# A change to a kernel

A Trainium2 kernel in Tile. Each change is traced through the code before it is run; then its result is given, and at the end why.

## The inputs

From the reference program:

~~~python
D_MODEL = 1024
BATCH = 1
SEQ = 512
DEPTH = 2
CTX_LEN = 256
GRID_W = 64
ROPE_THETA = 10000.0
NORM_EPS = 1e-6
QBLOCK = 128
HEAD_DIM = 64
GROUP_W = D_MODEL // 4
MIX_W = 4 * GROUP_W
A_HEADS = GROUP_W // HEAD_DIM
A_KV_HEADS = A_HEADS // 2
SSM_HEAD_DIM = 64
SSM_HEADS = GROUP_W // SSM_HEAD_DIM
SSM_STATE = 128
SSM_GROUPS = 2
SSM_CONV = 3
SSM_CHUNK = 64
SSM_CONV_CH = GROUP_W + 2 * SSM_GROUPS * SSM_STATE
C_HEADS = GROUP_W // HEAD_DIM
C_KV_HEADS = C_HEADS // 2
WINDOW = 128
MLA_HEADS = 4
MLA_V_DIM = GROUP_W // MLA_HEADS
MLA_NOPE = 64
MLA_ROPE = 32
MLA_Q_RANK = 192
MLA_KV_RANK = 128
D_FF = 2816
FFN_CONV = 3
A_COLS = (A_HEADS + 2 * A_KV_HEADS) * HEAD_DIM
B_COLS = GROUP_W + SSM_CONV_CH + 2 * SSM_HEADS
C_COLS = (C_HEADS + 2 * C_KV_HEADS) * HEAD_DIM
D_COLS = MLA_Q_RANK + MLA_KV_RANK + MLA_ROPE
IN_COLS = A_COLS + B_COLS + C_COLS + D_COLS
IN_SPLITS = [A_COLS, A_COLS + B_COLS, A_COLS + B_COLS + C_COLS]
~~~

The reference program's inputs, by name, type and shape:

~~~text
x: float32 [1, 512, 1024]
c: float32 [1, 1024]
ctx: float32 [1, 256, 1024]
c_ctx: float32 [1024]
norm1_w: float32 [2, 1024]
w_mod: float32 [2, 1024, 6144]
b_mod: float32 [2, 6144]
w_in: float32 [2, 1024, 2408]
attn_q_norm: float32 [2, 64]
attn_k_norm: float32 [2, 64]
ssm_conv_w: float32 [2, 768, 3]
ssm_conv_b: float32 [2, 768]
ssm_dt_bias: float32 [2, 2, 4]
ssm_a_log: float32 [2, 2, 4]
ssm_d: float32 [2, 4]
ssm_norm_w: float32 [2, 256]
win_sink: float32 [2, 4]
mla_q_norm: float32 [2, 192]
mla_w_uq: float32 [2, 192, 384]
mla_kv_norm: float32 [2, 128]
mla_w_ukv: float32 [2, 128, 512]
w_out: float32 [2, 1024, 1024]
norm2_w: float32 [2, 1024]
ffn_w_up: float32 [2, 1024, 5632]
ffn_conv_w: float32 [2, 2816, 3]
ffn_conv_b: float32 [2, 2816]
ffn_w_down: float32 [2, 2816, 1024]
final_norm_w: float32 [1024]
~~~

## The kernel

This version passes the check below. Parts that the changes do not touch are left out, as marked.

~~~python
from contextlib import ExitStack
import numpy as np
import concourse.bass as bass
import concourse.tile as tile
from concourse import mybir
from concourse._compat import with_exitstack
F32 = mybir.dt.float32
F32R = mybir.dt.float32r
BF16 = mybir.dt.bfloat16
I32 = mybir.dt.int32
AF = mybir.ActivationFunctionType
ALU = mybir.AluOpType
AX = mybir.AxisListType
D = 1024
SEQ = 512
CTX = 256
TOK = SEQ + CTX
DEPTH = 2
KD = D // 128
D_FF = 2816
NJ = D_FF // 128
HD = 64
GRID_W = 64
THETA = 10000.0
EPS = 1e-6
NEG = -1e30
QS = HD ** -0.5
DS = 96 ** -0.5
GROUPS = (2, 4, 6, 8, 10, 12, 14, 16, 19)
LOOK = 3
AHEAD = 10
NA, NC, NS = 0, 0, 12
WY = 4
WA, WC, WM, WD = 0.3, 0.3, 1.3, 1.0
N_S3 = 41
N_W4 = 16
N_TINY = 27
SD = (1, 3)
E4 = True
STEP = 256
NP1 = 4
WP = 0.6
WQ, DQ = 0, 0
V0, V1, HC = 3, 0, 12
TK = 2
POOLK = (1, 3, 5, 7)
UPS = [(j, i) for j in range(NJ) for i in (1, 0)]
LASTM = 4
HA, HB = 0, 2
H2 = [(slice(0, 256), 0), (slice(256, SEQ), 0)]
LAT = slice(0, SEQ)
CT = slice(SEQ, TOK)
SEG = [LAT, CT]
SEGW = [SEQ, CTX]
LC = [(LAT, 0), (CT, 1)]
PARTS = [
    ("n1", 8), ("n2", 8), ("bmod", 48), ("qn", 1), ("kn", 1), ("scw", 18), ("scb", 6), ("snw", 2),
    ("sd", 2), ("mqn", 2), ("mkn", 1), ("fcw", 66), ("fcb", 22), ("sink", 4), ("dtb", 8), ("alog", 8),
]
POFF = {}
# ... lines 61 to 64 left out
NPAR = _o
CONSTS = [("ident", 128), ("ones", 128), ("sel", 2), ("fnw", 8), ("cosA", 512), ("sinA", 512), ("cosM", 512),
          ("sinM", 512), ("uf", 128), ("ub", 128), ("bones", 128)]
N_CON0 = 266
COFF = {}
_o = 0
for _n, _w in CONSTS:
    COFF[_n] = (_o, _w)
    _o += _w
NCON = _o
SWAP16 = [(i + 16) % 32 for i in range(32)]
SWAP8 = [(i // 16) * 16 + (i + 8) % 16 for i in range(32)]
T_AQ, T_AK, T_CQ, T_CK, T_Z, T_X, T_B, T_C, T_DQ, T_DX, T_DKV = 0, 2, 3, 5, 6, 8, 10, 12, 14, 15, 16
NT_IN = 17
@with_exitstack
def trunk(ctx: ExitStack, tc: tile.TileContext, a, out):
    nc = tc.nc
    pe, act, dve, pool = nc.tensor, nc.scalar, nc.vector, nc.gpsimd
    P1 = ctx.enter_context(tc.tile_pool(name="keep", bufs=1))
    PW = ctx.enter_context(tc.tile_pool(name="work", bufs=2))
    PX = ctx.enter_context(tc.tile_pool(name="spill", bufs=1, space=bass.MemoryType.DRAM))
    xd = PX.tile([128, KD, TOK], F32, name="xd")
    PS = ctx.enter_context(tc.tile_pool(name="ps", bufs=2, space=bass.MemoryType.PSUM))
    def b2(name):
        return PS.tile([128, 1024], F32, tag="b2", name=name, bufs=2)
    def b1(name):
        return PS.tile([128, 512], F32, tag="b1", name=name, bufs=4)
    def acc(name, segs):
        return [b1(name)[:, 0:SEGW[s]] for s in segs]
    def acc2(name, segs):
        t = b2(name)
        return [t[:, SEG[s]] for s in segs]
    def s3(name, dt=F32, shape=(TOK,)):
        n = int(np.prod(shape))
        t = PW.tile([128, TOK], dt, tag="s3", name=name, bufs=N_S3)[:, :n]
        if len(shape) == 2:
            t = t.rearrange("p (a b) -> p a b", b=shape[1])
        elif len(shape) == 3:
            t = t.rearrange("p (a b c) -> p a b c", b=shape[1], c=shape[2])
        return t
    def w4(name, shape=(1024,), dt=F32R):
        n = int(np.prod(shape))
        t = PW.tile([128, 1024], dt, tag="w4", name=name, bufs=N_W4)[:, :n]
        if len(shape) == 2:
            t = t.rearrange("p (a b) -> p a b", b=shape[1])
        elif len(shape) == 3:
            t = t.rearrange("p (a b c) -> p a b c", b=shape[1], c=shape[2])
        return t
    def tiny(name, w=48):
        return PW.tile([128, 48], F32, tag="tiny", name=name, bufs=N_TINY)[:, :w]
    def mm(out, lhsT, rhs, start, stop, **kw):
        pe.matmul(out, lhsT, rhs, start=start, stop=stop, **kw)
    def split(hi, lo, src):
        act.copy(hi, src)
        dve.tensor_tensor(lo, src, hi.bitcast(F32), op=ALU.subtract)
    def psplit(hi, lo, src):
        act.copy(hi, src)
        pool.tensor_tensor(lo, src, hi.bitcast(F32), op=ALU.subtract)
    def run(*streams):
        live = [[g, w, 0.0] for g, w in streams]
        while live:
            s = min(live, key=lambda e: e[2])
            try:
                next(s[0])
                s[2] += 1.0 / s[1]
            except StopIteration:
                live.remove(s)
    def waits(n):
        for _ in range(n):
            yield
    def chain(*gens):
        for g in gens:
            yield from g
    x = []
    def get_x(src, sl=slice(0, TOK), new=True):
        if new:
            x[:] = [s3(f"x{m}") for m in range(KD)]
        for m in range(KD):
            nc.sync.dma_start(x[m][:, sl], src[:, m, sl])
    cT = P1.tile([128, KD, 2], F32, tag="cT", name="cT")
    con = P1.tile([128, NCON], F32, tag="con", name="con")
    par = [P1.tile([128, NPAR], F32, tag=f"par{l}", name=f"par{l}") for l in range(DEPTH)]
    cb = P1.tile([128, 3, 128], BF16, tag="cb", name="cb")
    nc.sync.dma_start(cT, a["cT"])
    nc.sync.dma_start(par[0], a["par"][0])
    nc.sync.dma_start(con[:, :N_CON0], a["con"][:, :N_CON0])
    def C(n):
        o, w = COFF[n]
        return con[:, o:o + w]
    def par_at(l, n, i=0, w=1):
        o, _ = POFF[n]
        return par[l][:, o + i:o + i + w]
    ident, ones, bones = C("ident"), C("ones"), C("bones")
    cact = P1.tile([128, KD, 32], F32, tag="cact", name="cact")
    dve.memset(cact, 0.0)
    act.activation(cact[:, :, 0:2], cT, AF.Silu)
    mod = [P1.tile([128, 2, 48], F32, tag=f"mod{l}", name=f"mod{l}") for l in range(DEPTH)]
    def mod_chunks(l, chs):
        for ch in chs:
            ps = b1("psm")
            for c in range(2):
                for q in range(2):
                    wm = w4("wm", (4, 256), F32)
                    nc.sync.dma_start(wm, a["wmod"][l, 2 * ch + c, q])
                    for g in range(4):
                        mm(ps[32 * g:32 * g + 32, 256 * c:256 * c + 256], cact[:, 4 * q + g, :], wm[:, g, :], q == 0, q == 1,
                           tile_position=(0, 32 * g))
                yield
            row = s3("mrow", F32, (512,))
            act.copy(row, ps)
            for i in range(4):
                mm(ps[:, 2 * i:2 * i + 2], row[:, 128 * i:128 * i + 128], C("sel"), True, True)
            dve.tensor_tensor(
                mod[l][:, :, 4 * ch:4 * ch + 4], ps[:, 0:8].rearrange("p (i t) -> p t i", t=2),
                par_at(l, "bmod", 4 * ch, 4).unsqueeze(1).to_broadcast([128, 2, 4]), op=ALU.add)
            yield
    def mod_pool(l, chs):
        for hc in [2 * ch + c for ch in chs for c in range(2)]:
            accs = s3("macc", F32, (2, 256))
            for q in range(2):
                wm = w4("wm", (4, 256), F32)
                nc.sync.dma_start(wm, a["wmod"][l, hc, q])
                for g in range(4):
                    first = q == 0 and g == 0
# ... lines 189 to 195 left out
            for t in range(2):
                for i in range(2):
                    mm(ps[:, 2 * t + i:2 * t + i + 1], accs[:, t, 128 * i:128 * i + 128], ones[:, 0:1], True, True)
            dve.tensor_tensor(
                mod[l][:, :, 2 * hc:2 * hc + 2], ps[:, 0:4].rearrange("p (t i) -> p t i", i=2),
                par_at(l, "bmod", 2 * hc, 2).unsqueeze(1).to_broadcast([128, 2, 2]), op=ALU.add)
            yield
    def load_w(src, n=KD * 128):
        raw = w4("raw", (1024,), F32)[:, :n]
        nc.sync.dma_start(raw, src)
        hl = (w4("whi")[:, :n], w4("wlo")[:, :n])
        split(*hl, raw)
        return hl
# ... lines 209 to 223 left out
    def rstd_cols(ps, n, w):
        y = tiny("ny", w)
        for _ in rstd_steps(ps, n, w, y):
            pass
        return y
    def bcast(cols, segs, tiles, heads=1):
        for s, ps in zip(segs, tiles):
            for i in range(SEGW[s] // 128):
                for e in range(heads):
                    j = (SEG[s].start // 128 + i) * heads + e
                    n = 128 // heads
                    src, dst = cols[:, j:j + 1].to_broadcast([128, n]), ps[n * e:n * e + n, 128 * i:128 * i + 128]
                    if heads == 1:
                        pe.transpose(dst, src, ident)
                    else:
                        mm(dst, src, ident, True, True, tile_position=(0, n * e))
        return tiles
    def tok_sums(ps, sqs, segs, rhs, w=1):
        for s in segs:
            for j in range(SEG[s].start // 128, SEG[s].stop // 128):
                for i, (sq, r) in enumerate(sqs):
                    mm(ps[:, w * j:w * j + w], sq[:r, 128 * j:128 * j + 128], rhs[:r, :], i == 0, i == len(sqs) - 1)
    class Norm:
        def __init__(self, parts, mods=None, srcs=()):
            self.parts, self.mods, self.srcs, self.ps, self.hls = parts, mods, srcs, None, None
            self.sq, self.hi, self.lo, self.t, self.gens = {}, [], [], {}, []
        def prefetch(self):
            self.hls = [load_w(src) for src in self.srcs]
        def start(self, i, wait=0):
            self.gens.append(self.stats(i, wait))
        def tick(self, n=1):
            for _ in range(n):
                if self.gens and next(self.gens[0], self) is self:
                    self.gens.pop(0)
        def drain(self):
            while self.gens:
                self.tick()
        def square(self, m, sl, eng):
            n = m if m in (0, 7) else 9
            if n == 9:
                sq = s3("sq")
            else:
                if n not in self.sq:
                    self.sq[n] = s3(f"sq{n}")
                sq = self.sq[n]
            act.activation(sq[:, sl], x[m][:, sl], AF.Square)
            if n == 9:
                eng.tensor_tensor(self.sq[0][:, sl], self.sq[0][:, sl], sq[:, sl], op=ALU.add)
# ... lines 272 to 288 left out
        def scales(self, half):
            l, wname, isc, _ = self.mods
            if half == 0:
                self.sct = tiny("msc", 16).rearrange("p (s k) -> p s k", k=8)
            b = 4 * half
            dve.scalar_tensor_tensor(self.sct[:, :, b:b + 4], mod[l][:, :, isc * 8 + b:isc * 8 + b + 4], 1.0,
                                     par_at(l, wname, b, 4).unsqueeze(1).to_broadcast([128, 2, 4]),
                                     op0=ALU.add, op1=ALU.mult)
        def first(self, i, k):
            sl, s = self.parts[i]
            if i == 0 and k % 4 == 0:
                self.scales(k // 4)
            t = s3("ht")[:, :sl.stop - sl.start]
            dve.scalar_tensor_tensor(t, x[k][:, sl], self.sct[:, s, k:k + 1], self.ps[:, sl], op0=ALU.mult, op1=ALU.mult)
            self.t[i, k] = t
# ... lines 304 to 323 left out
    def first_item(norm, tiles, halfway=None):
        def load():
            if norm.hls is None:
                norm.prefetch()
            return norm.hls
# ... lines 329 to 373 left out
        return load, begin, 4
    def gemm(items):
        posts = []
        def step():
            for g in list(posts):
                if next(g, posts) is posts:
                    posts.remove(g)
        w = items[0][0]()
        for i, (_, begin, *late) in enumerate(items):
            late = late[0] if late else 0
            quanta, post = begin(w)
            for q, _ in enumerate(quanta):
                if q == late and i + 1 < len(items):
                    w = items[i + 1][0]()
                step()
                yield
            if next(post, posts) is not posts:
                posts.append(post)
        while posts:
            step()
            yield
# ... lines 395 to 408 left out
    def mixers(l, norm, halfway, mods):
# ... lines 410 to 413 left out
        QW = TOK if wc else SEQ
        def in_tile(t, segs, post, mw=128):
            def begin(hl):
                take, rest = post()
                return dense(take, hl, h, segs, mw, STEP), rest
            return (lambda: load_w(a["win"][l, t]), begin)
        def rope(dst, src, cos, sin, mask, rows=slice(0, 128)):
            sh = s3("rsh")
            dve.stream_shuffle(sh[rows, LAT], src[rows, LAT], mask)
            dve.tensor_tensor(dst[rows, LAT], src[rows, LAT], cos[rows], op=ALU.mult)
            pool.tensor_tensor(sh[rows, LAT], sh[rows, LAT], sin[rows], op=ALU.mult)
            dve.tensor_tensor(dst[rows, LAT], dst[rows, LAT], sh[rows, LAT], op=ALU.add)
        class Half:
            def __init__(self, prep, score, todo, vhl, yf, hh, tok0, sink, ctxq):
                self.__dict__.update(locals())
# ... lines 429 to 481 left out
        def values(hf):
            yp = b1("psy")
            vhl = hf.vhl()
            def pr(i, kt, c0, c1):
                if hf.ctxq:
                    return hf.pb[:, i, kt, c0:c1]
                return hf.pa[i][:, kt, c0:c1] if kt < 4 else hf.pb[:, i, kt - 4, c0:c1]
# ... lines 489 to 495 left out
            t = PW.tile([64, 256], F32, tag="yt", name="yt", bufs=1)
            act.copy(t, yp[64:128, 0:256])
            dve.tensor_tensor(hf.yf()[64 * hf.hh:64 * hf.hh + 64, hf.tok0:hf.tok0 + 256], yp[0:64, 0:256], t, op=ALU.add)
        def attention(halves):
            units = []
            for hf in halves:
                units += [(hf, 0)] if hf.ctxq else [(hf, 0), (hf, 1)]
            got = {}
            n = len(units)
            for i in range(n + LOOK + 1):
                for j in range(i, min(n, i + AHEAD + 1)):
                    units[j][0].prep()
                if i < n:
                    got[i] = scores(*units[i])
                j = i - LOOK - 1
                if j >= 0 and (j + 1 == n or units[j + 1][1] == 0):
                    values(units[j][0])
                j = i - LOOK
                if 0 <= j < n:
                    turn(*units[j], got.pop(j))
                yield
        ALL6 = [(j, j, 0, 256) for j in range(6)]
        CTX2 = [(0, 4, 0, 256), (1, 5, 0, 256)]
        def once(f):
            box = []
            def g():
                if not box:
                    box.append(f())
                return box[0]
            return g
        def gqa(q, k, vt, sinkp, banded, ys):
            kmap = [(0, 256, 0), (512, 256, 256), (256, 256, 512)] if banded else [(0, TOK, 0)]
            cpos = 256 if banded else 512
# ... lines 529 to 532 left out
                def get_kv(r0=r0, kv=kv):
                    kh, kl = s3("kh", F32R), s3("kl", F32R)
                    for s0, n, d0 in kmap:
                        for r in (slice(0, 64), slice(64, 128)):
                            act.copy(kh[r, d0:d0 + n], k[r0, s0:s0 + n])
                        for r in (slice(0, 64), slice(64, 128)):
                            pool.tensor_tensor(kl[r, d0:d0 + n], k[r0, s0:s0 + n], kh[r0, d0:d0 + n].bitcast(F32),
                                              op=ALU.subtract)
                    vhl = s3("vhl", F32R, (6, 128))
                    psplit(vhl[:, :, 0:64], vhl[:, :, 64:128], vt[:, :, 64 * kv:64 * kv + 64])
                    ys.append(s3("yf"))
                    return kh, kl, vhl, ys[-1]
# ... lines 545 to 549 left out
                    def get_q(kv=kv, rh=rh, rl=rl):
                        qh = s3("qh", F32R)
                        act.copy(qh[rh, :QW], q[kv][rh, :QW])
                        pool.tensor_tensor(qh[rl, :QW], q[kv][rh, :QW], qh[rh, :QW].bitcast(F32), op=ALU.subtract)
                        return qh
                    get_q = once(get_q)
                    def prep(get_kv=get_kv, get_q=get_q):
                        get_kv()
                        get_q()
                    def sink(hd=hd):
                        return None if sinkp is None else (sinkp[0][:, hd:hd + 1], sinkp[1][:, hd:hd + 1])
                    def sc_mm(ps, q0, c0, w, masks=(), get_kv=get_kv, get_q=get_q, rh=rh):
                        kh, kl = get_kv()[:2]
                        qh = get_q()
                        qs = slice(q0, q0 + 128)
                        for o in range(0, w, 512):
                            n = min(512, w - o)
                            mm(ps[:, o:o + n], qh[:, qs], kh[:, c0 + o:c0 + o + n], True, False)
                            ms = [m for m in masks if o <= m[1] < o + n]
                            mm(ps[:, o:o + n], qh[rh, qs], kl[rh, c0 + o:c0 + o + n], False, not ms)
                            for i, (mi, mo) in enumerate(ms):
                                mm(ps[:, mo:mo + 128], cb[:, 0, :], cb[:, mi, :], False, i == len(ms) - 1)
                    def vhl(get_kv=get_kv):
                        return get_kv()[2]
                    def yf(get_kv=get_kv):
                        return get_kv()[3]
# ... lines 576 to 600 left out
                        def score(ps, qi, sc_mm=sc_mm):
                            sc_mm(ps, 512 + 128 * qi, cpos, CTX)
# ... lines 603 to 607 left out
            def post():
                sq, qw = s3("sq"), s3("qw")
                def take(s, p):
                    act.activation(sq[:, SEG[s]], p, AF.Square)
                    act.activation(qw[:, SEG[s]], p, AF.Copy, scale=w)
                return take, rest(sq, qw)
            def rest(sq, qw):
                pn = b1("psn")
                tok_sums(pn, [(sq, 128)], segs, bones[:, 0:128:64], 2)
                y = rstd_cols(pn, HD, 12 if len(segs) > 1 else 8)
                rope(dst, qw, C("cosA"), C("sinA"), SWAP16)
                yield
                yield
                rs = bcast(y, segs, acc2("psr", segs), 2)
                dve.tensor_tensor(dst[:, LAT], dst[:, LAT], rs[0], op=ALU.mult)
                if len(segs) > 1:
                    dve.tensor_tensor(dst[:, CT], qw[:, CT], rs[1], op=ALU.mult)
                yield
# ... lines 626 to 633 left out
        def v_item(j, box=[]):
            def load():
                if j == 0:
                    vta.append(s3("vta", F32, (6, 128)))
                    vtc.append(s3("vtc", F32, (6, 128)))
                    box[:] = [(k0, k1, load_w(a["wv"][l][:, 264 * k0:264 * k1], (k1 - k0) * 264))
                              for k0, k1 in ((0, 3), (3, 6), (6, 8))]
            def begin(_):
                pv = b1("psv")
                sl = slice(128 * j, 128 * j + 128)
                def quanta():
                    for k0, k1, hl in box:
                        for k in range(k0, k1):
                            wsl = slice((k - k0) * 264, (k - k0) * 264 + 264)
                            for jj, (hh, wi) in enumerate(((h[0], 0), (h[1], 0), (h[0], 1))):
                                mm(pv[:, 0:264], hh[k][:, sl], hl[wi][:, wsl], k == 0 and jj == 0,
                                   k == KD - 1 and jj == 2)
                        yield
                def post():
                    act.copy(vta[0][:, j, :], pv[:, 0:128])
                    act.copy(vtc[0][:, j, :], pv[:, 128:256])
                    dve.tensor_copy(dtr[:, j, :], pv[:, 256:264])
                    yield
# ... lines 657 to 659 left out
        def c_post(sc, segs, box):
            def post():
                dst = s3("cqk")
                box.append(dst)
                qw = s3("qw", F32, (SEQ,))
                def take(s, p):
                    act.activation(dst[:, CT] if s else qw, p, AF.Copy, scale=sc)
                return take, rest(dst, qw)
            def rest(dst, qw):
                rope(dst, qw, C("cosA"), C("sinA"), SWAP16)
                yield
            return post
# ... lines 672 to 674 left out
        def d_post(box, segs, r, then=None):
            def post():
                box.append(s3("dlow"))
                t = box[-1]
                def take(s, p):
                    act.copy(t[0:r, SEG[s]], p[0:r])
                return take, then() if then else iter(())
            return post
        def norm_split(srcs, n, segs, res):
            W = TOK if len(segs) > 1 else SEQ
# ... lines 685 to 704 left out
        def q_then():
            mqn = tiny("mqn", 2)
            dve.tensor_scalar(mqn, par_at(l, "mqn", 0, 2), DS, None, op0=ALU.mult)
            kr.append(s3("kr"))
            rr = slice(64, 96)
            rope(kr[0], dq[1], C("cosM"), C("sinM"), SWAP8, rr)
            act.copy(kr[0][rr, CT], dq[1][rr, CT])
            yield from norm_split([(dq[0], 128, mqn[:, 0:1]), (dq[1], 64, mqn[0:64, 1:2])], 192, qsegs, d_low)
        ckv = []
        def kv_then():
            yield from norm_split([(dkv[0], 128, par_at(l, "mkn"))], 128, both, ckv)
        d_items = [in_tile(T_DQ, qsegs, d_post(dq, qsegs, 128)), in_tile(T_DX, both, d_post(dq, both, 96, q_then), 96),
                   in_tile(T_DKV, both, d_post(dkv, both, 128, kv_then))]
        zs, xbc = [], []
        hw = tiny("hw", 24)
        dve.tensor_scalar(hw, par_at(l, "scw", 0, 24), 0.5, None, op0=ALU.mult)
        def x_post(i, segs):
            W = TOK if len(segs) > 1 else SEQ
            def post():
                c = s3("cv")
                def take(s, p):
                    b, e, w = SEG[s].start, SEG[s].stop, SEGW[s]
                    act.activation(c[:, b:e], p, AF.Identity, bias=hw[:, 18 + i:19 + i], scale=hw[:, 3 * i + 1:3 * i + 2])
                    dve.scalar_tensor_tensor(c[:, b + 1:e], p[:, 0:w - 1], hw[:, 3 * i:3 * i + 1], c[:, b + 1:e],
                                             op0=ALU.mult, op1=ALU.add)
                    dve.scalar_tensor_tensor(c[:, b:e - 1], p[:, 1:w], hw[:, 3 * i + 2:3 * i + 3], c[:, b:e - 1],
                                             op0=ALU.mult, op1=ALU.add)
                return take, rest(c)
            def rest(c):
                dst, th = s3(f"xbc{i}"), s3("th")
                xbc.append(dst)
                act.activation(th[:, :W], c[:, :W], AF.Tanh)
                dve.scalar_tensor_tensor(dst[:, :W], th[:, :W], 1.0, c[:, :W], op0=ALU.add, op1=ALU.mult)
                yield
            return post
        def z_post():
            zs.append(s3("zs"))
            zh, th = s3("zh"), s3("th")
            def take(s, p):
                act.activation(th[:, SEG[s]], p, AF.Tanh, scale=0.5)
                act.activation(zh[:, SEG[s]], p, AF.Copy, scale=0.5)
            return take, z_rest(zh, th)
        def z_rest(zh, th):
            dve.scalar_tensor_tensor(zs[-1][:, :QW], th[:, :QW], 1.0, zh[:, :QW], op0=ALU.add, op1=ALU.mult)
            yield
        b_items = []
        for i in range(6):
            segs = both if i < 4 else qsegs
            b_items.append(in_tile(T_X + i, segs, x_post(i, segs)))
        b_items += [in_tile(T_Z + i, qsegs, z_post) for i in range(2)]
        y_b = []
        def c8(t):
            return t.rearrange("p (c e) -> p c e", e=8)
        def dch(t):
            return t.rearrange("p (d c h) -> p d c h", d=2, c=6)
        def cdh(t):
            return t.rearrange("p (c d h) -> p d c h", c=6, d=2)
        def col(t, d, c):
            return t[:, 24 * d + 4 * c:24 * d + 4 * c + 4]
        def scan():
            xs, bm, cm = xbc[0:2], xbc[2:4], xbc[4:6]
            v, e_, s_, r_, s2 = (tiny(n) for n in ("dtv", "dte", "dts", "dtp", "dt2"))
            dve.tensor_tensor(c8(v), dtr, par_at(l, "dtb", 0, 8).unsqueeze(1).to_broadcast([128, 6, 8]), op=ALU.add)
            act.activation(e_, v, AF.Abs)
            act.activation(e_, e_, AF.Exp, scale=-1.0)
            dve.tensor_scalar(s_, e_, 2.0, None, op0=ALU.add)
            dve.reciprocal(s_, s_)
            dve.tensor_tensor(s_, s_, e_, op=ALU.mult)
            dve.tensor_tensor(s2, s_, s_, op=ALU.mult)
            dve.tensor_scalar(r_, s2, 1.0 / 17, None, op0=ALU.mult)
            for n in (15, 13, 11, 9, 7, 5, 3):
                dve.scalar_tensor_tensor(r_, r_, 1.0 / n, s2, op0=ALU.add, op1=ALU.mult)
            dve.scalar_tensor_tensor(r_, r_, 1.0, s_, op0=ALU.add, op1=ALU.mult)
            dve.tensor_scalar(v, v, 0.0, None, op0=ALU.max)
            dt, an, dta = tiny("dt"), tiny("an", 8), tiny("dta")
            dve.scalar_tensor_tensor(dt, r_, 2.0, v, op0=ALU.mult, op1=ALU.add)
            act.activation(an, par_at(l, "alog", 0, 8), AF.Exp)
            dve.scalar_tensor_tensor(c8(dta), c8(dt), -1.0, an.unsqueeze(1).to_broadcast([128, 6, 8]),
                                     op0=ALU.mult, op1=ALU.mult)
            cs, tot, wd, dec, dtd = (tiny(n) for n in ("cs", "tot", "wd", "dec", "dtd"))
            ps = b1("pscs")
            for d in range(2):
                mm(ps[:, 24 * d:24 * d + 24], C("uf" if d == 0 else "ub"), c8(dta)[:, :, 4 * d:4 * d + 4], True, True)
            mm(ps[:, 48:96], ones, dta, True, True)
            act.copy(cs, ps[:, 0:48])
            act.copy(dch(tot), cdh(ps[:, 48:96]))
            act.activation(dec, tot, AF.Exp)
            dve.tensor_tensor(tot, tot, cs, op=ALU.subtract)
            act.activation(wd, tot, AF.Exp)
            act.copy(dch(dtd), cdh(dt))
            dve.tensor_tensor(wd, wd, dtd, op=ALU.mult)
            yield
            order = [4, 5, 0, 1, 2, 3]
            seqs = ([4, 5, 0, 1, 2, 3], [5, 4, 3, 2, 1, 0])
            xtk = [s3("xtk", F32, (3, 256)) for _ in range(2)]
            btk = [s3("btk", F32, (3, 256)) for _ in range(2)]
            hin = [s3("hin", F32, (3, 256)) for _ in range(4)]
            def xt(c):
                return xtk[c // 3][:, c % 3, :]
            def bt(c):
                return btk[c // 3][:, c % 3, :]
            def hs(c, d):
                return hin[2 * d + c // 3][:, c % 3, :]
            for c in (4, 5, 0, 3, 1, 2):
                sl = slice(128 * c, 128 * c + 128)
                pt = b1("pxb")
                for i, src in enumerate(xs + bm):
                    pe.transpose(pt[:, 128 * i:128 * i + 128], src[:, sl], ident)
                act.copy(xt(c), pt[:, 0:256])
                act.copy(bt(c), pt[:, 256:512])
                yield
            def heads(t):
                return t.rearrange("p (h q) -> p h q", q=64)
            def wide(t):
                return t.unsqueeze(2).to_broadcast([128, 4, 64])
            def pass_on(i):
                xw = s3("xw", F32, (2, 256))
                for d in range(2):
                    c, nx = seqs[d][i], seqs[d][i + 1]
                    pool.tensor_tensor(heads(xw[:, d]), heads(xt(c)), wide(col(wd, d, c)), op=ALU.mult)
                    ps = b1("pstt")
                    for g in range(2):
                        mm(ps[:, 128 * g:128 * g + 128], bt(c)[:, 128 * g:128 * g + 128], xw[:, d, 128 * g:128 * g + 128],
                           True, True)
                    if i == 0:
                        act.copy(hs(nx, d), ps[:, 0:256])
                    else:
                        pool.tensor_tensor(heads(hs(nx, d)), heads(hs(c, d)), wide(col(dec, d, c)), op=ALU.mult)
                        dve.tensor_tensor(hs(nx, d), hs(nx, d), ps[:, 0:256], op=ALU.add)
            y_b.extend(xs)
            def decays(c):
                if E4:
                    ce, ee = w4("ec", (2, 512), F32), w4("e", (2, 4, 128), F32)
                    ecs, es = [ce[:, 0], ce[:, 1]], [ee[:, 0], ee[:, 1]]
                else:
                    ecs, es = [s3("ec", F32, (512,)) for _ in range(2)], [s3("e", F32, (4, 128)) for _ in range(2)]
                for d in range(2):
                    ps = b1("pscr")
                    for hd in range(4):
                        pe.transpose(ps[:, 128 * hd:128 * hd + 128], col(cs, d, c)[:, hd:hd + 1].to_broadcast([128, 128]),
                                     ident)
                    act.activation(ecs[d], ps, AF.Exp)
                    for hd in range(4):
                        act.activation(es[d][:, hd, :], ps[:, 128 * hd:128 * hd + 128], AF.Relu, scale=-1.0,
                                       bias=col(cs, d, c)[:, hd:hd + 1])
                if E4:
                    act.activation(ee, ee, AF.Exp, scale=-1.0)
                else:
                    for e in es:
                        act.activation(e, e, AF.Exp, scale=-1.0)
                return ecs, es
            def groups(t):
                return t.rearrange("p (g l) -> p g l", l=128).unsqueeze(2).to_broadcast([128, 2, 2, 128])
            def weights(c, ecs, es):
                sl = slice(128 * c, 128 * c + 128)
                psg = b1("psg")
                for g in range(2):
                    mm(psg[:, 128 * g:128 * g + 128], bm[g][:, sl], cm[g][:, sl], True, True)
                gm = s3("gm", F32, (2, 256))
                for d in range(2):
                    tri = C("uf" if d == 0 else "ub").unsqueeze(1).to_broadcast([128, 2, 128])
                    dve.tensor_tensor(gm[:, d].rearrange("p (g l) -> p g l", l=128),
                                      psg[:, 0:256].rearrange("p (g l) -> p g l", l=128), tri, op=ALU.mult)
                    e4 = es[d].rearrange("p (g h) l -> p g h l", h=2)
                    dve.tensor_tensor(e4, e4, groups(gm[:, d]), op=ALU.mult)
                    for g in range(2):
                        e3 = ecs[d][:, 256 * g:256 * g + 256].rearrange("p (h q) -> p h q", q=128)
                        eng = dve if d else pool
                        eng.tensor_tensor(e3, e3, cm[g][:, sl].unsqueeze(1).to_broadcast([128, 2, 128]), op=ALU.mult)
            def outputs(c, ecs, es):
                sl = slice(128 * c, 128 * c + 128)
                yp = [b1("psyb") for _ in range(2)]
                xd_ = s3("xdt", F32, (2, 256))
                for d in range(2):
                    pool.tensor_tensor(heads(xd_[:, d]), heads(xt(c)), wide(col(dtd, d, c)), op=ALU.mult)
                for hd in range(4):
                    r = 64 * (hd % 2)
                    o = yp[hd // 2][r:r + 64, 0:128]
                    offs = [d for d in range(2) if c != (4, 5)[d]]
                    for i, d in enumerate(offs):
                        mm(o, hs(c, d)[:, 64 * hd:64 * hd + 64], ecs[d][:, 128 * hd:128 * hd + 128], i == 0,
                           False, tile_position=(0, r))
                    for d in range(2):
                        mm(o, xd_[:, d, 64 * hd:64 * hd + 64], es[d][:, hd, :], not offs and d == 0, d == 1,
                           tile_position=(0, r))
                for t in range(2):
                    dve.scalar_tensor_tensor(y_b[t][:, sl], xs[t][:, sl], par_at(l, "sd", t), yp[t][:, 0:128],
                                             op0=ALU.mult, op1=ALU.add)
            seq = order if wc else order[2:]
            got = {}
            for i in range(5):
                pass_on(i)
                yield
                if i in SD:
                    got[SD.index(i)] = decays(seq[SD.index(i)])
                    yield
            for i in range(len(seq) + 2):
                if i < len(seq):
                    if i not in got:
                        got[i] = decays(seq[i])
                        yield
                if 0 <= i - 1 < len(seq):
                    weights(seq[i - 1], *got[i - 1])
                    yield
                if i >= 2:
                    outputs(seq[i - 2], *got.pop(i - 2))
                    yield
            sqs = []
            for t in range(2):
                dve.tensor_tensor(y_b[t][:, :QW], y_b[t][:, :QW], zs[t][:, :QW], op=ALU.mult)
                sq = s3("sq")
                act.activation(sq[:, :QW], y_b[t][:, :QW], AF.Square)
                sqs.append((sq, 128))
                yield
            yield
            pn = b1("psn")
            tok_sums(pn, sqs, qsegs, ones[:, 0:1])
            yield
            y = tiny("ny", QW // 128)
            for i, _ in enumerate(rstd_steps(pn, 256, QW // 128, y)):
                if i % 4 == 3:
                    yield
            yield
            rs = bcast(y, qsegs, acc("psr", qsegs))
            yield
            for t in range(2):
                for s, r in zip(qsegs, rs):
                    dve.scalar_tensor_tensor(y_b[t][:, SEG[s]], y_b[t][:, SEG[s]], par_at(l, "snw", t), r, op0=ALU.mult,
                                             op1=ALU.mult)
            yield
        y_d = []
        mla_halves = []
        def mla_prologue():
            wq = [w4("wq", (2, 512)) for _ in range(2)]
            for i, (r, nm) in enumerate(((128, "wuqa"), (64, "wuqb"))):
                wr = w4("raw", (1024,), F32)
                nc.sync.dma_start(wr[:r, :384], a[nm][l])
                split(wq[0][:r, i, :384], wq[1][:r, i, :384], wr[:r, :384])
            wr = w4("raw", (1024,), F32)
            nc.sync.dma_start(wr[:, :512], a["wukv"][l])
            wk = w4("wk", (2, 512))
            split(wk[:, 0], wk[:, 1], wr[:, :512])
# ... lines 947 to 949 left out
            for j in range(6):
                ps = b1("psv")
                sl = slice(128 * j, 128 * j + 128)
                for jj, (hh, wi) in enumerate(((ckh, 0), (ckl, 0), (ckh, 1))):
                    mm(ps[:, 0:256], hh[:, sl], wk[:, wi, 256:512], jj == 0, jj == 2)
                for hd in range(4):
                    split(vd[hd][:, j, 0:64], vd[hd][:, j, 64:128], ps[:, 64 * hd:64 * hd + 64])
                yield
            def up_q(t):
                ps = acc("psq", qsegs)
                for i, r in ((0, 128), (1, 64)):
                    for jj, (wi, lo) in enumerate(((0, 0), (0, 1), (1, 0))):
                        for s, p in zip(qsegs, ps):
                            mm(p, wq[wi][:r, i, 128 * t:128 * t + 128], cqs[i][lo][:r, SEG[s]], i == 0 and jj == 0,
                               i == 1 and jj == 2)
                return ps
# ... lines 966 to 971 left out
            yield
            halves = mla_halves
            for pr in range(2):
                def get_pair(pr=pr):
                    qps = up_q(pr)
                    r = []
                    for hh in range(2):
# ... lines 979 to 981 left out
                        for s, p in zip(qsegs, qps):
                            split(qh_[0:64, SEG[s]], ql_[0:64, SEG[s]], p[rh])
                        q4 = qr[32 * hd:32 * hd + 32, :QW]
                        act.copy(qh_[64:96, :QW], q4)
                        dve.tensor_tensor(ql_[64:96, :QW], q4, qh_[64:96, :QW].bitcast(F32), op=ALU.subtract)
                        r.append([qh_, ql_])
                    kps = acc("psk", both)
                    for jj, (wi, hh) in enumerate(((0, ckh), (0, ckl), (1, ckh))):
                        for s, p in zip(both, kps):
                            mm(p, wk[:, wi, 128 * pr:128 * pr + 128], hh[:, SEG[s]], jj == 0, jj == 2)
# ... lines 992 to 1001 left out
                for hh in range(2):
                    hd = 2 * pr + hh
                    def sc_mm(ps, q0, segs, get_pair=get_pair, hh=hh):
                        qh_, ql_, kh_, kl_ = get_pair()[0][hh]
                        qs = slice(q0, q0 + 128)
                        for jj, (q_, k_) in enumerate(((qh_, kh_), (ql_, kh_), (qh_, kl_))):
                            for o, sl in segs:
                                mm(ps[:, o:o + sl.stop - sl.start], q_[0:96, qs], k_[0:96, sl], jj == 0, jj == 2)
                    def yf(get_pair=get_pair):
                        return get_pair()[1]
                    def vhl(hd=hd):
                        return vd[hd]
                    def no_sink():
                        return None
                    for hb in range(2):
                        def score(ps, qi, hb=hb, sc_mm=sc_mm):
                            sc_mm(ps, 256 * hb + 128 * qi, ((0, LAT), (512, CT)))
                            return TOK, 0
                        halves.append(Half(get_pair, score, ALL6, vhl, yf, hh, 256 * hb, no_sink, False))
                    if wc:
                        def score(ps, qi, sc_mm=sc_mm):
                            sc_mm(ps, 512 + 128 * qi, ((0, CT),))
                        halves.append(Half(get_pair, score, CTX2, vhl, yf, hh, SEQ, no_sink, True))
            yield
        nsink = tiny("nsink", 4)
        dve.tensor_scalar(nsink, par_at(l, "sink", 0, 4), -1.0, None, op0=ALU.mult)
        y_a, y_c = [], []
        run((gemm(a_items + v_items), 1.0))
        def some_mods(n):
            for _ in range(min(n, len(mods))):
                i, hc = mods.pop(0)
                yield from mod_chunks(i, [hc])
        run((gqa(aq, ak, vta[0], None, False, y_a), 1.0), (gemm(c_items), 0.3), (some_mods(NA), WA))
        run((gqa(cq, ck[0], vtc[0], (par_at(l, "sink", 0, 4), nsink), True, y_c), 1.0),
            (gemm(d_items + b_items), 1.5), (some_mods(NC), WC))
        yhi, ylo = [], []
        def y_split(ys):
            for y in ys:
                yhi.append(s3("yhi", F32R))
                ylo.append(s3("ylo", F32R))
                psplit(yhi[-1][:, :QW], ylo[-1][:, :QW], y[:, :QW])
                yield
        def late():
            yield from waits(WY)
            yield from y_split(y_a + y_b + y_c)
        run((chain(scan(), late()), 1.0), (chain(some_mods(NS), mla_prologue(), attention(mla_halves)), WM))
        for y in y_d:
            yhi.append(s3("yhi", F32R))
            ylo.append(s3("ylo", F32R))
            split(yhi[-1][:, :QW], ylo[-1][:, :QW], y[:, :QW])
        get_x(a["xT"] if l == 0 else xd, slice(0, QW))
        norm2 = Norm(LC if wc else H2, (l, "n2", 4, 3), [a["wup"][l, j, i] for j, i in UPS[:3]])
        def out_tile(m, hl, sl, s, tick=False):
            ps = b1("pso")[:, :sl.stop - sl.start]
            for k in range(KD):
                if tick:
                    norm2.tick()
                for j, (wi, hh) in enumerate(((0, yhi), (0, ylo), (1, yhi))):
                    mm(ps, hl[wi][:, k * 128:k * 128 + 128], hh[k][:, sl], k == 0 and j == 0, k == KD - 1 and j == 2)
            dve.scalar_tensor_tensor(x[m][:, sl], ps, mod[l][:, s, 16 + m:17 + m], x[m][:, sl], op0=ALU.mult, op1=ALU.add)
            norm2.square(m, sl, pool)
        hls = {}
        def get_hl(m):
            if m < KD and m not in hls:
                hls[m] = load_w(a["wout"][l, m])
# ... lines 1067 to 1071 left out
        for m in range(LASTM, KD):
            get_hl(m)
        for i, (sl, s) in enumerate(norm2.parts):
            for m in range(LASTM, KD):
                out_tile(m, hls[m], sl, s, i > 0)
# ... lines 1077 to 1081 left out
    def ffn(l, norm, nxt, pool_chs):
        wc = l < DEPTH - 1
        segs = [0, 1] if wc else [0]
        W = TOK if wc else SEQ
        h = (norm.hi, norm.lo)
        def down(us, hls, last):
            for ss in ([[p] for p in nxt.parts] if last else [LC[:len(segs)]]):
                for m in range(KD):
                    if last:
# ... lines 1091 to 1093 left out
                    if last:
                        nxt.tick(TK)
                    for i, u in enumerate(us):
                        for j, (wi, ui) in enumerate(((0, 0), (0, 1), (1, 0))):
                            for (sl, _), p in zip(ss, ps):
                                mm(p, hls[i][wi][:, 128 * m:128 * m + 128], u[ui][:, sl], i == 0 and j == 0,
                                   i == len(us) - 1 and j == 2)
                    for (sl, s), p in zip(ss, ps):
                        dve.scalar_tensor_tensor(x[m][:, sl], p, mod[l][:, s, 40 + m:41 + m], x[m][:, sl],
# ... lines 1103 to 1108 left out
                if last and ss[0][0].start == 0:
                    nxt.start(0, 2)
        us, cs, hls = [], {}, {}
        def gate(j):
            def post():
                c = s3("fc")
                cs[j] = c
                def take(s, p):
                    b, e, w = SEG[s].start, SEG[s].stop, SEGW[s]
                    act.activation(c[:, b:e], p, AF.Identity, bias=par_at(l, "fcb", j),
                                   scale=par_at(l, "fcw", 3 * j + 1))
                    dve.scalar_tensor_tensor(c[:, b + 1:e], p[:, 0:w - 1], par_at(l, "fcw", 3 * j), c[:, b + 1:e],
                                             op0=ALU.mult, op1=ALU.add)
                    dve.scalar_tensor_tensor(c[:, b:e - 1], p[:, 1:w], par_at(l, "fcw", 3 * j + 2), c[:, b:e - 1],
                                             op0=ALU.mult, op1=ALU.add)
                return take, rest(c)
            def rest(c):
                act.activation(c[:, :W], c[:, :W], AF.Silu)
                yield
            return post
        def up(j):
            def post():
                def take(s, p):
                    c = cs[j][:, SEG[s]]
                    dve.tensor_tensor(c, c, p, op=ALU.mult)
                return take, rest()
            def rest():
                c = cs.pop(j)
                u = (s3("uhi", F32R), s3("ulo", F32R))
                split(u[0][:, :W], u[1][:, :W], c[:, :W])
                us.append(u)
                yield
            return post
        def up_item(j, i, post):
            def begin(hl):
                take, rest = post()
                return dense(take, hl, h, segs), rest
            return (lambda: load_w(a["wup"][l, j, i])), begin
        def down_item(j0, j1):
            def load():
                return [load_w(a["wdn"][l, j]) for j in range(j0, j1)]
            def begin(hls):
                return down(us[j0:j1], hls, j1 == NJ), iter(())
            return load, begin
        def post_of(j, i):
            return gate(j) if i else up(j)
# ... lines 1155 to 1163 left out
    def first_srcs(l):
        return [a["win"][l, t] for t in (T_AQ, T_AQ + 1, T_AK)]
    norm = Norm(LC, (0, "n1", 1, 0), first_srcs(0))
    chunks = mod_chunks(0, (2, 0, 3, 1))
    def one(n=1):
        for _ in range(3 * n):
            next(chunks)
    def ctx_sq():
        for m in range(KD):
            norm.square(m, CT, dve)
# ... lines 1174 to 1202 left out
    def halfway(k):
        if k == HA:
            for _ in range(3):
                next(chunks)
        if k == HB:
            for _ in chunks:
                pass
            for t, src in ((con[:, N_CON0:], a["con"][:, N_CON0:]), (cb, a["cb"]), (par[1], a["par"][1])):
                t0 = t[:, 0, 0:1] if t is cb else t[:, 0:1]
                dve.tensor_copy(t0, mod[0][:, 0, HC:HC + 1])
                nc.sync.dma_start(t, src)
# ... lines 1214 to 1234 left out
def _tables(n, rot_dim):
    rows = n // GRID_W
    row = np.repeat(np.arange(rows, dtype=np.float32), GRID_W)
    col = np.tile(np.arange(GRID_W, dtype=np.float32), rows)
    half = rot_dim // 2
    inv = np.power(np.float32(THETA), -np.arange(0, half, 2, dtype=np.float32) / np.float32(half)).astype(np.float32)
    ar, ac = row[:, None] * inv[None, :], col[:, None] * inv[None, :]
    ang = np.concatenate([ar, ar, ac, ac], axis=-1).astype(np.float32)
    q = rot_dim // 4
    sign = np.where((np.arange(rot_dim) // q) % 2 == 0, -1.0, 1.0).astype(np.float32)
    return np.cos(ang).T.astype(np.float32), (np.sin(ang) * sign).T.astype(np.float32)
def _layout(inp):
# ... lines 1247 to 1249 left out
    L = DEPTH
    def kt(w):
        return w.reshape(L, w.shape[1] // 128, 128, w.shape[2])
# ... lines 1253 to 1273 left out
    def put(n, arr):
        b, wd = POFF[n]
        p[:, :, b:b + wd] = arr
    def cols_(arr):
        return arr.reshape(L, -1, 128).transpose(0, 2, 1)
# ... lines 1279 to 1281 left out
    put("qn", np.tile(g["attn_q_norm"], (1, 2))[..., None])
    put("kn", np.tile(g["attn_k_norm"], (1, 2))[..., None])
# ... lines 1284 to 1298 left out
    def putc(n, arr):
        b, wd = COFF[n]
        c[:, b:b + wd] = arr
    ca, sa = _tables(SEQ, HD)
    cm, sm = _tables(SEQ, 32)
    putc("cosA", np.tile(ca, (2, 1)))
    putc("sinA", np.tile(sa, (2, 1)))
    putc("cosM", np.tile(cm, (4, 1)))
    putc("sinM", np.tile(sm, (4, 1)))
# ... lines 1308 to 1327 left out
def kernel(**inputs):
# ... lines 1329 to 1333 left out
    for n, v in lay.items():
        arrays[f"in_{n}_dram"] = v
        a[n] = nc.dram_tensor(f"in_{n}_dram", v.shape, mybir.dt.from_np(v.dtype), kind="ExternalInput").ap()
    out = nc.dram_tensor("out_0_dram", (KD, 128, SEQ), F32, kind="ExternalOutput").ap()
# ... lines 1338 to 1343 left out
~~~

## The check

Each version is built for the chip and then run in the instruction-level simulator with its race detector on. The run must end, and the outputs must be finite and agree with the reference within bounds. A version can fail by a data race, a semaphore race, a deadlock, NaN or inf, wrong values, a read of memory that it has not written, or a refusal by the build. The simulator fills memory that was never written with NaN and refuses most reads of bytes that still belong to an earlier tile. Tile gives a tile its slot at its first write; tiles of one tag take their slots in the order in which the code first writes them, while other ready work may be reordered; a deadlock over slots is found when the kernel is built. The race detector takes semaphore waits and drains, with what follows from them, as order. Queue order serves between TensorE's matmuls and transposes, except in the row-tile case below; on another engine it does not order a compute instruction's write after an earlier compute instruction's read, whatever the distance. It also counts as data races, when nothing orders them, two engines on one PSUM bank and 32-partition quadrant, reads included; two matmuls from different row tiles of one tiling mode into one bank and quadrant; and two Pool instructions in which different Q7 cores both read or both write the same 16 partitions, the cores being counted from each operand's start partition. A wait on an engine's compute instruction covers its earlier compute instructions. Most reads of SBUF or PSUM bytes last written under another tensor's name are refused, padding included.

## Change 1, to the kernel above

~~~diff
--- before.py
+++ after.py
@@ -31,15 +31,16 @@
 AHEAD = 10
 NA, NC, NS = 0, 0, 12
 WY = 4
-WA, WC, WM, WD = 0.3, 0.3, 1.3, 1.0
+NB, WB, WL = 4, 1.0, 1.0
+WA, WC, WM, WD = 0.3, 0.3, 1.0, 1.0
 N_S3 = 41
 N_W4 = 16
 N_TINY = 27
 SD = (1, 3)
 E4 = True
 STEP = 256
-NP1 = 4
-WP = 0.6
+NP1 = 8
+WP = 0.3
 WQ, DQ = 0, 0
 V0, V1, HC = 3, 0, 12
 TK = 2
@@ -84,6 +85,7 @@
     PW = ctx.enter_context(tc.tile_pool(name="work", bufs=2))
     PX = ctx.enter_context(tc.tile_pool(name="spill", bufs=1, space=bass.MemoryType.DRAM))
     xd = PX.tile([128, KD, TOK], F32, name="xd")
+    yd = PX.tile([128, DEPTH, 4, TOK], F32, name="yd")
     PS = ctx.enter_context(tc.tile_pool(name="ps", bufs=2, space=bass.MemoryType.PSUM))
     def b2(name):
         return PS.tile([128, 1024], F32, tag="b2", name=name, bufs=2)
@@ -761,8 +763,8 @@
             return t.rearrange("p (c d h) -> p d c h", c=6, d=2)
         def col(t, d, c):
             return t[:, 24 * d + 4 * c:24 * d + 4 * c + 4]
-        def scan():
-            xs, bm, cm = xbc[0:2], xbc[2:4], xbc[4:6]
+        cs, tot, wd, dec, dtd = (tiny(n) for n in ("cs", "tot", "wd", "dec", "dtd"))
+        def scan_head():
             v, e_, s_, r_, s2 = (tiny(n) for n in ("dtv", "dte", "dts", "dtp", "dt2"))
             dve.tensor_tensor(c8(v), dtr, par_at(l, "dtb", 0, 8).unsqueeze(1).to_broadcast([128, 6, 8]), op=ALU.add)
             act.activation(e_, v, AF.Abs)
@@ -781,7 +783,7 @@
             act.activation(an, par_at(l, "alog", 0, 8), AF.Exp)
             dve.scalar_tensor_tensor(c8(dta), c8(dt), -1.0, an.unsqueeze(1).to_broadcast([128, 6, 8]),
                                      op0=ALU.mult, op1=ALU.mult)
-            cs, tot, wd, dec, dtd = (tiny(n) for n in ("cs", "tot", "wd", "dec", "dtd"))
+            yield
             ps = b1("pscs")
             for d in range(2):
                 mm(ps[:, 24 * d:24 * d + 24], C("uf" if d == 0 else "ub"), c8(dta)[:, :, 4 * d:4 * d + 4], True, True)
@@ -794,6 +796,10 @@
             act.copy(dch(dtd), cdh(dt))
             dve.tensor_tensor(wd, wd, dtd, op=ALU.mult)
             yield
+        def scan():
+            while len(xbc) < 4:
+                yield
+            xs, bm = xbc[0:2], xbc[2:4]
             order = [4, 5, 0, 1, 2, 3]
             seqs = ([4, 5, 0, 1, 2, 3], [5, 4, 3, 2, 1, 0])
             xtk = [s3("xtk", F32, (3, 256)) for _ in range(2)]
@@ -858,6 +864,7 @@
             def weights(c, ecs, es):
                 sl = slice(128 * c, 128 * c + 128)
                 psg = b1("psg")
+                cm = xbc[4:6]
                 for g in range(2):
                     mm(psg[:, 128 * g:128 * g + 128], bm[g][:, sl], cm[g][:, sl], True, True)
                 gm = s3("gm", F32, (2, 256))
@@ -898,6 +905,8 @@
                 if i in SD:
                     got[SD.index(i)] = decays(seq[SD.index(i)])
                     yield
+            while len(xbc) < 6:
+                yield
             for i in range(len(seq) + 2):
                 if i < len(seq):
                     if i not in got:
@@ -909,6 +918,9 @@
                 if i >= 2:
                     outputs(seq[i - 2], *got.pop(i - 2))
                     yield
+            while len(zs) < 2:
+                yield
+            yield
             sqs = []
             for t in range(2):
                 dve.tensor_tensor(y_b[t][:, :QW], y_b[t][:, :QW], zs[t][:, :QW], op=ALU.mult)
@@ -1032,19 +1044,31 @@
                 i, hc = mods.pop(0)
                 yield from mod_chunks(i, [hc])
         run((gqa(aq, ak, vta[0], None, False, y_a), 1.0), (gemm(c_items), 0.3), (some_mods(NA), WA))
+        yhi, ylo = [], []
+        def spill(ys, o):
+            for i, y in enumerate(ys):
+                nc.sync.dma_start(yd[:, l, o + i, :QW], y[:, :QW])
+        spill(y_a, 0)
         run((gqa(cq, ck[0], vtc[0], (par_at(l, "sink", 0, 4), nsink), True, y_c), 1.0),
-            (gemm(d_items + b_items), 1.5), (some_mods(NC), WC))
-        yhi, ylo = [], []
+            (chain(scan_head(), gemm(b_items[:NB])), WB))
         def y_split(ys):
             for y in ys:
+                if isinstance(y, int):
+                    i, y = y, s3("ys")
+                    nc.sync.dma_start(y[:, :QW], yd[:, l, i, :QW])
                 yhi.append(s3("yhi", F32R))
                 ylo.append(s3("ylo", F32R))
                 psplit(yhi[-1][:, :QW], ylo[-1][:, :QW], y[:, :QW])
                 yield
         def late():
             yield from waits(WY)
-            yield from y_split(y_a + y_b + y_c)
-        run((chain(scan(), late()), 1.0), (chain(some_mods(NS), mla_prologue(), attention(mla_halves)), WM))
+            yield from y_split([0, 1] + y_b + [2, 3])
+        def latent():
+            yield from gemm(b_items[NB:6] + d_items + b_items[6:])
+            yield from mla_prologue()
+            yield from attention(mla_halves)
+        spill(y_c, 2)
+        run((chain(scan(), late()), 1.0), (latent(), WL), (some_mods(NS), WM))
         for y in y_d:
             yhi.append(s3("yhi", F32R))
             ylo.append(s3("ylo", F32R))
~~~

### Trace

1. The diff, hunk by hunk.
- Constants: adds `NB, WB, WL = 4, 1.0, 1.0`, sets WM 1.3 to 1.0, NP1 4 to 8, WP 0.6 to 0.3.
- `yd`: a new DRAM tile [128, DEPTH, 4, TOK] in the spill pool.
- `scan` is split: cs, tot, wd, dec, dtd (tag tiny) move out to the mixer's scope, the dt arithmetic moves into `scan_head`, with one extra yield before `pscs`.
- New `scan` waits on `len(xbc) < 4`, and `weights` takes `cm = xbc[4:6]` late.
- New waits: `len(xbc) < 6` before the chunk loop, and `len(zs) < 2` plus one yield before the gating.
- Driver: y_a and y_c (tag s3) are stored to yd. Run 2 holds scan_head and four b items. `y_split` reloads slots 0..3. `latent` takes the other seven items, then MLA. Run 3 has three streams.

2. `yd`. Is every byte read back also written? `spill(y_a, 0)` writes `yd[:, l, 0..1, :QW]` and `spill(y_c, 2)` writes 2..3. Each gqa appends one `yf` per kv head, and there are two, so each list has two entries. `y_split([0, 1] + y_b + [2, 3])` reads indices 0 to 3 of the same `l`, over the same `:QW`. Both spills come after the `run` that finishes the attention, so both row halves of each `yf` have been issued through `values`. In layer 1 QW is 512 and the context columns are neither stored nor loaded. The tile comes from a pool, as xd does, so the RAW through DRAM is tracked and becomes a semaphore wait. The Trainium skill says that the queue alone would not order two such DMAs; the completion semaphore does. The name yd has its own tag.

3. The order of yhi. Formerly y_a, y_b, y_c, then y_d; now 0, 1, y_b, 2, 3, then y_d. The list for `late` is built when `late` resumes after `scan`, so `y_b.extend(xs)` has run. The eight K-tiles meet `wout` in the same order. `psplit` on a reloaded `ys` tile uses Pool on SBUF operands over 128 partitions, which is legal.

4. The closures of the split scan. `decays`, `outputs` and `pass_on` use cs, wd, dec and dtd; these are now free variables from the mixer's scope. No line of `scan` assigns any of the five. `scan_head` assigns v, e_, s_, r_, s2, dt, an, dta and ps, none used later. The write of `wd` with dtd precedes its last yield, and run 2 exhausts `chain(scan_head(), ...)` before run 3. `dtr` is written by the v items in the first gemm run. `cm` is used only in `weights`, where it is now local.

5. xbc. The b items with i = 0..3 finish in run 2, since `gemm` drains posts. `rest(c)` appends dst and issues Tanh and the multiply in the same resumption, so a count of 6 means that the writes of xbc[5] are already issued. Items 4 and 5 are first in latent, so indices 4 and 5 keep their order. In layer 1 they are W = 512 wide, and the chunk list `order[2:]` = 0..3 stays below column 512; `pass_on` needs xs and bm only, which cover TOK.

6. zs: is a count of 2 also a written tile? `z_post` runs `zs.append(s3("zs"))` at `begin`, while the write is in `z_rest`, run after the item's last quantum. So the count can be 2 while zs[1] is unwritten, unlike xbc. The single extra yield does not by itself cover a whole item. The z_rest of item 0 runs before item 1's begin, so `zs[-1]` names the right tile.

7. Does scan get there early? Weights are 1.0 and 1.0, so scan and latent advance step for step. Let Q be the quanta per item. Scan takes 6 (transposes) + 5 (`pass_on`) + 2 (SD decays) = 13 steps, then in layer 0 4 decays + 6 weights + 6 outputs = 16, reaching the zs test near step 30. In layer 1 it is 2 + 4 + 4 = 10, near step 24. zs[1] is written at about step 7Q + 1. With Q = 3 that is 22, before both. If Q were 8, begin would be at step 49 and the write at 57; scan would see two entries near 50 and read zs[1] two steps later, a read of an unwritten tile.

8. Which Q holds? `dense` is left out, so Q is not known. What is printed: `in_tile` passes STEP = 256, and TOK/256 is 3, SEQ/256 is 2. If a quantum is one 256-column slice, layer 0 gives 21 steps and layer 1 gives 2+2+2+3+3+2+2 = 16, both ahead of 30 and 24. The old weights fit that: eleven items at 1.5 beside an attention of some 24 steps. The risk stays open but is not shown to be a fault.

9. s3 slots, 41. Now the 16 tiles of h live into run 3. Near the last z item: h 16, xbc 6, xtk 2, hin 4, query splits about 4, kr 1, ckv 2, zs 2 make 37; btk is gone after `pass_on` 4 at step 13. zh and th give 39; gm, xdt, xw, mrow are short-lived and each is freed by readers that need no later tile of the tag. `norm_split` is partly unseen, so the sum is an estimate. The spilled y_a and y_c have freed 4 slots, and h is gone before `mla_prologue` writes vd. It is tight but under 41 for what must be held together.

10. b1, 4 buffers. An item may hold two accumulators and `psm` one across yields, if `dense` uses b1, while `outputs` takes two. The second yp tile may wait for the first: matmuls for hd 0 and 1 fill yp[0], and its `scalar_tensor_tensor` needs nothing of yp[1], so yp[0] can be released. The `psr` pair held over a yield is likewise freed by DVE reads that need only `y_b`. No cycle forms. Two live tiles never share a bank, so collisions between engines stay closed by Tile's ordering.

11. w4, 16 slots. Held decays: two sets of two before the xbc wait, at most three sets after it, so 6; gemm holds whi and wlo plus a next raw, whi and wlo, so 5; wm adds one or two. wq and wk come after gemm, adding 3. Under 16.

12. tiny, 27. The five scan columns live longer, with ten-odd temporaries of scan_head freed in run 2. hw, mqn, nsink and `ny` add a few. No pressure near 27. NP1 and WP feed left-out lines, and how chunks are divided is not visible.

13. Weighing. No certain fault appears on the printed lines. The riskiest access is the gating read of `zs[1]`, closed only by the step count of step 7 with few quanta per item; the second risk is the s3 total. If either fails it would be an unwritten read or a slot deadlock. The forecast is a pass, with moderate confidence.

Verdict before the run: it passes the check (chance of passing: 66 in 100).

### Result

The version passed the check.

## Why change 1 passed

A near version deadlocked:

~~~text
DeadlockException: Deadlock detected!
Tile e_3691 (needed by I-3699, InstActivation from kernel.py::853) is waiting for a slot of tag 's3' of pool 'work' (bufs=41); all of that tag's slots are held by dlow_3408, dlow_3595, e_3380, e_3381, e_3538, e_3539, ec_3379, ec_3536, ec_3689, hhi0_275, hhi1_276, hhi2_277, hhi3_278, hhi4_279, hhi5_280, hhi6_281, hhi7_282, hin_3035, hin_3036, hin_3037, hin_3038, hlo0_283, hlo1_284, hlo2_285, hlo3_286, hlo4_287, hlo5_288, hlo6_289, hlo7_290, xbc0_2244, xbc1_2480, xbc2_2701, xbc3_2930, xbc4_3212, xbc5_3404, xtk_3031, xtk_3032, yf_1905, yf_1929, yf_942, yf_958.
[cut]
~~~

From that version to this one:

~~~diff
--- before.py
+++ after.py
@@ -38,5 +38,5 @@
 N_TINY = 27
 SD = (1, 3)
-E4 = False
+E4 = True
 STEP = 256
 NP1 = 8
@@ -86,4 +86,5 @@
     PX = ctx.enter_context(tc.tile_pool(name="spill", bufs=1, space=bass.MemoryType.DRAM))
     xd = PX.tile([128, KD, TOK], F32, name="xd")
+    yd = PX.tile([128, DEPTH, 4, TOK], F32, name="yd")
     PS = ctx.enter_context(tc.tile_pool(name="ps", bufs=2, space=bass.MemoryType.PSUM))
     def b2(name):
@@ -1044,9 +1045,16 @@
                 yield from mod_chunks(i, [hc])
         run((gqa(aq, ak, vta[0], None, False, y_a), 1.0), (gemm(c_items), 0.3), (some_mods(NA), WA))
+        yhi, ylo = [], []
+        def spill(ys, o):
+            for i, y in enumerate(ys):
+                nc.sync.dma_start(yd[:, l, o + i, :QW], y[:, :QW])
+        spill(y_a, 0)
         run((gqa(cq, ck[0], vtc[0], (par_at(l, "sink", 0, 4), nsink), True, y_c), 1.0),
             (chain(scan_head(), gemm(b_items[:NB])), WB))
-        yhi, ylo = [], []
         def y_split(ys):
             for y in ys:
+                if isinstance(y, int):
+                    i, y = y, s3("ys")
+                    nc.sync.dma_start(y[:, :QW], yd[:, l, i, :QW])
                 yhi.append(s3("yhi", F32R))
                 ylo.append(s3("ylo", F32R))
@@ -1055,9 +1063,10 @@
         def late():
             yield from waits(WY)
-            yield from y_split(y_a + y_b + y_c)
+            yield from y_split([0, 1] + y_b + [2, 3])
         def latent():
             yield from gemm(b_items[NB:6] + d_items + b_items[6:])
             yield from mla_prologue()
             yield from attention(mla_halves)
+        spill(y_c, 2)
         run((chain(scan(), late()), 1.0), (latent(), WL), (some_mods(NS), WM))
         for y in y_d:
~~~

Slots of tag `s3` are the tightest resource. The change moves seven projection items into `latent`, beside `scan`, so the 16 `hhi`/`hlo` tiles stay live while the scan holds its own. In the kernel before the change, `gemm(d_items + b_items)` ended before `scan` began, which protected it.

The near version's message lists all 41 holders: 16 h, 6 `xbc`, 4 `hin`, 2 `xtk`, 2 `dlow`, 4 `yf`, 4 `e` and 3 `ec`, while `e_3691` waits. The four `yf` could be freed only by `y_split`, which `late` reaches after `scan`. The h tiles must last until the items in `latent` finish. The wait that closes the cycle is not named; likely those items' tiles come behind `e_3691` in first-write order.

Two edits remove 11 of these holders. `spill(y_a, 0)` and `spill(y_c, 2)` put the attention outputs in `yd`, and `y_split` reloads them later. `E4 = True`, already set before this change, takes `ec` and `e` from tag `w4`. Which edit alone would suffice was not run.

The rule comes from the check and the message: a tile takes its slot at first write, and a tag has only its `bufs`.

On a chip. No chip run of this version is shown, and a pass in the simulator leaves that open.

The trace in hindsight. The forecast was right. Step 9 decided it: spilling frees four `s3` slots, and its terms do sum to 37, then 39. It did not name `E4` as the reason the decays stay out of `s3`, though step 11 counts them under `w4`.

Step 12 is false: "ten-odd temporaries of scan_head" are eight: v, e_, s_, r_, s2, dt, an, dta.

Step 8 guessed the quanta from `STEP`, since `dense` is left out. Steps 9 and 10 also rested on unseen `norm_split` and `dense`. The pass settles, within the check, the doubts over `zs[1]` and slot deadlock; the exact peak remains unprinted. Neither feared second fault appeared in the run.

To carry over. When work is moved to overlap a phase that formerly followed it, list the tiles of each shared tag that both now keep live, and find for each the reader that releases it and whether that reader comes after the waiting write.
